# A change to a kernel

A Trainium2 kernel in raw Bass. Each change is traced through the code before it is run; then its result is given, and at the end why.

## The inputs

From the reference program:

~~~python
D_MODEL = 2048
BATCH = 1
SEQ = 256
DEPTH = 1
DEC_BATCH = 8
DEC_SEQ = 1
PAST_LEN = 2048
PAGE_SIZE = 128
A_HEADS = 12
A_HD = 64
A_W = A_HEADS * A_HD
BRANCHES = ((128, 1), (512, 4), (2048, 16))
MAX_WIN = max(w for w, _ in BRANCHES)
A_SCALE = A_HD ** -0.5
NUM_BUCKETS = 32
MAX_DISTANCE = MAX_WIN
POOL_WINDOWS = (2, 4, 8, 16)
POOL_G = len(POOL_WINDOWS)
POOL_W = D_MODEL - A_W
POOL_C = POOL_W // POOL_G
POOL_HIST = max(POOL_WINDOWS) - 1
IN_W = 3 * A_W + POOL_W
N_MEM = 256
X_HEADS = 4
X_HD = 128
X_W = X_HEADS * X_HD
X_SCALE = X_HD ** -0.5
N_GROUPS = 4
E_PER_GROUP = 8
N_EXPERTS = N_GROUPS * E_PER_GROUP
TOP_K = 2
D_EXPERT = 512
MOE_BLOCK = 128
EPS = 1e-6
kernel_name = "hymba_dilated_pool_hmoe_step"
~~~

The reference program's inputs, by name, type and shape:

~~~text
x_prompt: float32 [1, 256, 2048]
x_sample: float32 [8, 1, 2048]
cache_win_k: float32 [1, 8, 2048, 12, 64]
cache_win_v: float32 [1, 8, 2048, 12, 64]
state_pool: float32 [1, 8, 15, 1280]
cache_mem_k: float32 [1, 8, 256, 4, 128]
cache_mem_v: float32 [1, 8, 256, 4, 128]
mem_prompt: float32 [1, 256, 2048]
rel_bias: float32 [32, 12]
norm_mix_g: float32 [1, 2048]
w_in: float32 [1, 2048, 3584]
q_norm_g: float32 [1, 64]
k_norm_g: float32 [1, 64]
pool_w: float32 [1, 4, 320, 320]
pool_scale: float32 [1, 1280]
w_out: float32 [1, 2048, 2048]
norm_cross_g: float32 [1, 2048]
norm_mem_g: float32 [1, 2048]
w_cq: float32 [1, 2048, 512]
w_ck: float32 [1, 2048, 512]
w_cv: float32 [1, 2048, 512]
cq_norm_g: float32 [1, 128]
ck_norm_g: float32 [1, 128]
w_co: float32 [1, 512, 2048]
norm_ffn_g: float32 [1, 2048]
w_rg: float32 [1, 2048, 4]
b_rg: float32 [1, 4]
w_re: float32 [1, 2048, 32]
b_re: float32 [1, 32]
w_e_gate: float32 [1, 32, 2048, 512]
w_e_up: float32 [1, 32, 2048, 512]
w_e_down: float32 [1, 32, 512, 2048]
~~~

## The kernel

This version passes the check below. Parts that the changes do not touch are left out, as marked.

~~~python
from contextlib import ExitStack
import math
import numpy as np
import concourse.bass as bass
from concourse import mybir
F32 = mybir.dt.float32
I32 = mybir.dt.int32
U32 = mybir.dt.uint32
ALU = mybir.AluOpType
ACT = mybir.ActivationFunctionType
AX = mybir.AxisListType
P = 128
D = 2048
KT = D // P
SEQ = 256
PT = SEQ // P
NB = 8
TOK = SEQ + NB
H, HD = 12, 64
AW = H * HD
POOL_WINDOWS = (2, 4, 8, 16)
PG, PC = 4, 320
PW = PG * PC
HIST = 15
IN_W = 3 * AW + PW
NCH = IN_W // 512
WB = 2048
NM = 256
XH, XD = 4, 128
XW = XH * XD
NG, EG = 4, 8
NE = NG * EG
# ... lines 33 to 35 left out
BLK = 32
OVB = 2 * TOK // BLK
NBLK = NE + OVB
NBUCKET, MAXD = 32, 2048
# ... lines 40 to 50 left out
        mult = sum(1 for w, s in BRANCHES if 0 <= d <= w and d % s == 0)
# ... lines 52 to 59 left out
NDEC = sum(DEC_ROWS)
DEC_DIST = ([P - r for r in range(P)] + [512 - 4 * r for r in range(96)] + [0] + [2048 - 16 * r for r in range(96)])
VG = 3
# ... lines 63 to 70 left out
NCORR = sum(n for _, _, n in CORR)
CONST_W = dict(ident=P, tri=P, moe=NE + NE + 3 + OVB + BLK, corr=NCORR, pools=PG * NB, flip=P, hmask=VC, sel=VG * NB,
               ohp=384, ohs=NDEC)
# ... lines 74 to 79 left out
def constants():
# ... lines 81 to 94 left out
    for g, lo, n in CORR:
        part("corr")[:, lo:lo + n] = POOL_WINDOWS[g] / (1.0 + np.arange(n))
    ps = part("pools").reshape(P, PG, NB)
    for g, w in enumerate(POOL_WINDOWS):
        for b in range(NB):
            ps[b * HIST + HIST - (w - 1):b * HIST + HIST, g, b] = 1.0 / w
    for g in range(VG):
        for b in range(NB):
            for hh in range(4):
                part("hmask")[32 * g + 4 * b + hh, HD * hh:HD * hh + HD] = 1.0
                part("sel")[32 * g + 4 * b + hh, NB * g + b] = 1.0
# ... lines 106 to 115 stand in the diff
           + ["kT"] * KT + ["rsum"] + ["qsum"] * 4 + ["xturn"] * 2 + ["xval", "xsturn", "xturn", "xval", "xsvals", "xturn", "xval",
                                                              "xsturned", "xval"])
def nth(order, name, j=0):
    return [i for i, x in enumerate(order) if x == name][j] + 1
def hybrid_decoder_layer(nc, a):
    with ExitStack() as ctx:
        def sem(name):
            return ctx.enter_context(nc.semaphore(name))
# ... lines 124 to 127 left out
        ring = sb("ring", [P, 3, 8192])
        xT = sb("xT", [P, KT, TOK])
        hreg = sb("hreg", [P, KT * TOK])
        Z = sb("Z", [P, 12576])
        qkm = sb("qkm", [P, 4096])
        ident = sb("ident", [P, P])
        tri = sb("tri", [P, P])
# ... lines 135 to 137 left out
        moec = sb("moec", [P, 2 * NE + 3 + OVB + BLK])
        poolsc = sb("poolsc", [P, PG, NB])
        corr = sb("corr", [P, NCORR])
        sel = sb("sel", [P, VG * NB])
        gT = sb("gT", [P, NGAIN])
        gE = sb("gE", [P, KT])
        gqk = sb("gqk", [P, 2, HD])
        gck = sb("gck", [P, 1, XD])
        st = sb("st", [P, 160])
        rbc = sb("rbc", [P, TOK])
        wr = sb("wr", [P, KT, 36])
        b36 = sb("b36", [P, 36])
# ... lines 150 to 157 left out
        dg = Z[:, 10368:10752].rearrange("p (t n) -> p t n", t=3)
        hmT = slot2[:, 0:KT * NM].rearrange("p (k t) -> p k t", k=KT)
        rb = psm[:, 0, 0:H]
        rbs = psm[:, 0, 16:144].rearrange("p (i h) -> p i h", i=4)
        bias = slot2[:, 4608:4608 + H * SEQ].rearrange("p (h j) -> p h j", h=H)
        bias_flat = slot2[:, 4608:4608 + H * SEQ]
        biasS = slot2[:, 7680:7680 + NDEC]
        flip = slot2[:, 8192 - P:8192]
        hankel = qkm[:, 0:H * SEQ]
        ohp = qkm[:, 0:384]
        ohs = qkm[:, 384:384 + NDEC]
# ... lines 169 to 172 left out
        mk = Z[:, 10752:11776].rearrange("p (t n) -> p t n", t=2)
# ... lines 174 to 195 left out
        CK, CV, IN0 = 0, 1, 2
        POOLW = IN0 + NCH
        WOUT = POOLW + 1
        CQ, CO = WOUT + 4, WOUT + 5
# ... lines 200 to 243 left out
        first_landed, const_landed = sem("first_landed"), sem("const_landed")
        x_landed = [sem(f"x_landed{i}") for i in range(3)]
        mem_landed = [sem("mem_landed0"), sem("mem_landed1")]
        w_landed = [sem("w_landed0"), sem("w_landed1")]
        v_filled, v_freed = sem("v_filled"), sem("v_freed")
        a_filled, a_freed = sem("a_filled"), sem("a_freed")
        dve_seq = sem("dve_seq")
        squared, mean_ready, root_ready = sem("squared"), sem("mean_ready"), sem("root_ready")
        scales_ready, diag_ready = sem("scales_ready"), sem("diag_ready")
        h_ready = sem("h_ready")
        zeros_ready, pads_ready = sem("zeros_ready"), sem("pads_ready")
        brow_stored, bias_landed = sem("brow_stored"), sem("bias_landed")
        qk_normed, mk_normed = sem("qk_normed"), sem("mk_normed")
        sample_stored, keys_stored, rows_stored, stored = sem("sample_stored"), sem("keys_stored"), sem("rows_stored"), sem("stored")
        copied = sem("copied")
        biased, exped, probs_ready = sem("biased"), sem("exped"), sem("probs_ready")
        state_landed, hmask_landed = sem("state_landed"), sem("hmask_landed")
        key_landed = [sem(f"key_landed{i}") for i in range(2)]
        val_landed = [sem(f"val_landed{i}") for i in range(3)]
        keys_used, vals_used = sem("keys_used"), sem("vals_used")
        s_biased, s_exped, s_probs = sem("s_biased"), sem("s_exped"), sem("s_probs")
        pvals_zero = sem("pvals_zero")
# ... lines 266 to 283 left out
        gu_landed, gu_used = [sem("gu_landed0"), sem("gu_landed1")], [sem("gu_used0"), sem("gu_used1")]
# ... lines 285 to 291 left out
        def cc(name, p=P):
            lo, hi = CONST_AT[name]
            return cdr[0:p, lo:hi]
        def wk(i):
            return ring[:, i % 2, :].rearrange("p (k n) -> p k n", k=KT)
        def piece_landed(eng, i):
            eng.wait_ge(w_landed[i % 2], 16 * (i // 2 + 1))
        def v_at(name, j=0):
            return nth(V_ORDER, name, j)
        def a_at(name, j=0):
            return nth(A_ORDER, name, j)
        N_FIRST, N_CONST = 7, 18
        SQ_OUT, SQ_CQ, SQ_CO = 10, 10 + KT, 14 + KT
        def piece_used(eng, i):
            if i in (CK, CV):
                eng.wait_ge(v_filled, v_at(("ck", "cv")[i]))
            elif i < IN0 + 4:
                eng.wait_ge(v_filled, v_at("in", i - IN0))
            elif i < POOLW:
                eng.wait_ge(a_filled, a_at("u", 4 * (i - IN0 - 4) + 1))
            elif i == POOLW:
                eng.wait_ge(a_filled, a_at("map", UT - 1))
            elif i < CQ:
                eng.wait_ge(v_filled, v_at("out", 4 * (i - WOUT) + 3))
            elif i == CQ:
                eng.wait_ge(v_filled, v_at("cq", 3))
# ... lines 318 to 325 left out
        def _(sp):
            def big(i):
                if i >= 2:
                    piece_used(sp, i - 2)
                dst = wk(i)
                if IN0 <= i < POOLW:
                    n = i - IN0
                    src = a["w_in"][0][:, 512 * n:512 * n + 512].rearrange("(k p) n -> p k n", p=P)
                elif i == POOLW:
                    dst, src = pw, a["pool_w"][0].rearrange("g c d -> (g c) d").rearrange("(k p) d -> p k d", p=P)
                elif WOUT <= i < CQ:
                    n = i - WOUT
                    src = a["w_out"][0][:, 512 * n:512 * n + 512].rearrange("(k p) n -> p k n", p=P)
                else:
                    src = a[{CK: "w_ck", CV: "w_cv", CQ: "w_cq", CO: "w_co"}[i]][0].rearrange("(k p) n -> p k n", p=P)
                    if i == CO:
                        dst = ring[:, i % 2, :].rearrange("p (k n) -> p k n", k=XH)
                sp.dma_start(dst, src).then_inc(w_landed[i % 2], 16)
            sp.dma_start(ident[:], cc("ident")).then_inc(first_landed, 16)
            for i, g in enumerate(("norm_mix_g", "norm_mem_g", "norm_cross_g", "norm_ffn_g")):
                sp.dma_start(grow[KT * i:KT * i + KT], a[g][0].rearrange("(k p) -> k p", p=P)).then_inc(first_landed, 16)
            sp.dma_start(grow[4 * KT:4 * KT + UT], a["pool_scale"][0].rearrange("(k p) -> k p", p=P)).then_inc(first_landed, 16)
# ... lines 348 to 369 stand in the diff
            sp.dma_start(b36[:, NG:36], a["b_re"].to_broadcast([P, NE])).then_inc(router_landed, 16)
            sp.wait_ge(v_freed, v_at("bias", 0))
            sp.dma_start(bias_dram[:, :], brow[0:H, :]).then_inc(brow_stored, 16)
            sp.wait_ge(brow_stored, 16)
            sp.wait_ge(v_freed, v_at("bias", 1))
            sp.dma_start(hankel.rearrange("p (h j) -> p h j", h=H),
                         bass.AP(tensor=bias_dram.tensor, offset=0, ap=[[1, P], [384, H], [1, SEQ]]))\
                .then_inc(bias_landed, 16)
            big(IN0)
            big(IN0 + 1)
            sp.wait_ge(mk_normed, 3)
            sp.dma_start(a["mem_k_prompt"][0, 0].rearrange("(t p) h e -> p t (h e)", p=P), mk).then_inc(mem_stored, 16)
# ... lines 382 to 392 left out
            sp.wait_ge(a_freed, a_at("sin", 4))
            sp.wait_ge(v_freed, v_at("in", 4))
            for dst, src in ((a["win_v_prompt"][0, 0].rearrange("(t p) h e -> p t (h e)", p=P), z[:, 0:2, 2 * AW:3 * AW]),
                             (a["win_v_sample"][0, :, WB - 1].rearrange("b h e -> b (h e)"), z[0:NB, 2, 2 * AW:3 * AW])):
                sp.dma_start(dst, src).then_inc(rows_stored, 16)
            big(IN0 + 6)
            big(POOLW)
            sp.dma_start(state[0:NB * HIST, :], a["state_pool"][0].rearrange("b s n -> (b s) n")).then_inc(state_landed, 16)
            sp.wait_ge(v_filled, v_at("score", 11))
            sp.dma_start(hmask, cc("hmask")).then_inc(hmask_landed, 16)
            big(WOUT)
            sp.wait_ge(a_freed, a_at("uout", 3))
            for lo, n, r in ((0, AW, 32), (AW, PW - AW, 64)):
                rows = z[r:r + 32, 2, 2 * AW:2 * AW + n]
                sp.dma_start(a["pool_prompt"][0, 0, :, lo:lo + n], rows[32 - NB - HIST:32 - NB]).then_inc(rows_stored, 16)
                sp.dma_start(a["pool_sample"][0, :, HIST - 1, lo:lo + n], rows[32 - NB:32]).then_inc(rows_stored, 16)
            for i in range(WOUT + 1, CO + 1):
                big(i)
            def gate_up(i, e, half):
                for m in range(2):
                    w = a[("w_e_gate", "w_e_up")[m]][0]
                    src = w[e] if isinstance(i, int) else w[bass.ds(e, 1)].rearrange("o k n -> (o k) n")
                    sp.dma_start(ring[:, half, 4096 * m:4096 * m + 4096].rearrange("p (k n) -> p k n", k=8),
                                 src.rearrange("(p k) n -> p k n", k=KT)[:, 8 * half:8 * half + 8, :])\
                        .then_inc(gu_landed[half], 16)
            def down(i, e):
                src = a["w_e_down"][0][e] if isinstance(i, int) else a["w_e_down"][0][bass.ds(e, 1)].rearrange("o k n -> (o k) n")
# ... lines 420 to 430 left out
            sp.wait_ge(v_filled, v_at("xsscore"))
            down(0, 0)
            sp.wait_ge(a_filled, a_at("xval", 3))
# ... lines 434 to 447 left out
            for t in range(3):
                sp.wait_ge(x_final, t + 1)
                if t < 2:
                    sp.dma_start(a["y_prompt"][0, t * P:(t + 1) * P, :], x3[:, t, :]).then_inc(stored, 16)
                else:
                    sp.dma_start(a["y_sample"][:, 0], x3[0:NB, 2, :]).then_inc(stored, 16)
            sp.wait_ge(stored, 3 * 16)
            sp.wait_ge(copied, (2 * NB + 1) * 16)
            sp.wait_ge(sample_stored, 2 * 16)
            sp.wait_ge(keys_stored, 16)
            sp.wait_ge(rows_stored, 6 * 16)
# ... lines 459 to 469 stand in the diff
                pool.dma_start(buf[0:96, 1], c[WB - 512:WB - P].rearrange("(r q) n -> r q n", q=4)[:, 0]).then_inc(landed, 16)
                pool.dma_start(buf[0:96, 2], c[0:1536].rearrange("(r q) n -> r q n", q=16)[:, 0]).then_inc(landed, 16)
                pool.dma_start(buf[96:97, 1], new).then_inc(landed, 16)
            def key_rows(b):
                if b >= 2:
                    pool.wait_ge(keys_used, b - 1)
                window_rows(0, b, kbuf[b % 2], key_landed[b % 2],
                            a["win_k_sample"][0, b, WB - 1:WB].rearrange("s h e -> s (h e)"))
                pool.dma_start(qrep[:, b % 2], qs_dram[b:b + 1, :].to_broadcast([P, AW])).then_inc(key_landed[b % 2], 16)
            def value_rows(b):
                if b >= 3:
                    pool.wait_ge(vals_used, b - 2)
                window_rows(1, b, vbuf[b % 3], val_landed[b % 3], z[b:b + 1, 2, 2 * AW:3 * AW])
# ... lines 483 to 505 stand in the diff
                value_rows(b)
            pool.wait_ge(v_filled, v_at("score", 11))
            value_rows(2)
            for b in range(3, NB):
                value_rows(b)
            pool.dma_start(a["pool_sample"][0, :, 0:HIST - 1], a["state_pool"][0, :, 1:HIST]).then_inc(copied, 16)
            pool.wait_ge(v_freed, v_at("svals"))
            for b in range(2):
# ... lines 514 to 522 stand in the diff
                pool.wait_ge(a_filled, a_at("kT", 2 * b - 3))
# ... lines 524 to 543 stand in the diff
            mm = nc.tensor.matmul
            turn = nc.tensor.transpose
            def vbank(name):
                nonlocal nv
                if nv >= 4:
                    pe.wait_ge(v_freed, nv - 3)
                assert nv >= len(V_ORDER) or V_ORDER[nv] == name, (nv, name, V_ORDER[nv])
                nv += 1
                return VB[(nv - 1) % 4]
            def abank(name):
                nonlocal na
                if na >= 4:
                    pe.wait_ge(a_freed, na - 3)
                assert A_ORDER[na] == name, (na, name, A_ORDER[na])
                na += 1
                return AB[(na - 1) % 4]
            def all_emptied():
                pe.wait_ge(v_freed, nv)
                pe.wait_ge(a_freed, na)
            def project(xt, w, tile, bk, filled, n=512):
                for k in range(KT):
                    last = mm(bk[:, 0:n], xt[:, k, tile * P:tile * P + P], w[:, k, 0:n], start=(k == 0), stop=(k == KT - 1))
                last.then_inc(filled, 1)
            def project_sample(w, bk, n):
                for k in range(KT):
                    for c in range(4):
                        last = mm(bk[32 * c:32 * c + NB, 0:n], hT[:, k, SEQ:TOK], w[:, k, n * c:n * c + n],
                                  start=(k == 0), stop=(k == KT - 1))
                last.then_inc(a_filled, 1)
            pe.wait_ge(first_landed, 16 * N_FIRST)
            turn(vbank("gains")[:, 0:NGAIN], grow, ident[0:NGAIN, 0:NGAIN]).then_inc(v_filled, 1)
            for t in range(2):
                pe.wait_ge(mem_landed[t], 16)
            for j in range(8):
                bk = vbank("mem")
                for i in range(2):
# ... lines 580 to 585 stand in the diff
                bk = abank("x")
                for t in range(2):
                    turn(bk[:, P * t:P * t + P], xraw[:, t, P * k:P * k + P], ident[:])
                turn(bk[:, SEQ:TOK], xraw[0:NB, 2, P * k:P * k + P], ident[0:NB, 0:NB]).then_inc(a_filled, 1)
            pe.wait_ge(const_landed, 16 * N_CONST)
            pe.wait_ge(zeros_ready, 2)
            bk = vbank("bias")
            mm(bk[0:H, 0:384], rb[0:33], ohp[0:33, :], start=True, stop=True).then_inc(v_filled, 1)
            bk = vbank("bias")
            mm(bk[:, 0:NDEC], rbs[0:33].rearrange("p i h -> p (i h)"), ohs[0:33, :], start=True, stop=True)\
                .then_inc(v_filled, 1)
            pe.wait_ge(diag_ready, 1)
            bk = vbank("scale")
            for t in range(3):
# ... lines 600 to 609 stand in the diff
                for j in range(2):
                    for t in range(2):
                        last = turn(bk[:, P * (2 * j + t):P * (2 * j + t) + P],
                                    mk[:, t, P * (2 * pair + j):P * (2 * pair + j) + P], ident[:])
                last.then_inc(a_filled, 1)
            pe.wait_ge(h_ready, KT)
            for n in range(5):
                width = 512 if n < 4 else 256
                piece_landed(pe, IN0 + n)
# ... lines 619 to 621 left out
                if n == 1:
                    pe.wait_ge(bias_landed, 16)
                    for f in range(6):
                        mm(vbank("flip")[:, :], flip, hankel[:, 512 * f:512 * f + 512], start=True, stop=True)\
                            .then_inc(v_filled, 1)
            def channels(j):
# ... lines 628 to 634 left out
                last.then_inc(a_filled, 1)
            def channel_rows(first, end):
                pe.wait_ge(a_freed, a_at("u", end - 1))
# ... lines 638 to 640 left out
                last.then_inc(a_filled, 1)
            def turn_queries_keys():
                pe.wait_ge(qk_normed, 3)
                for s in range(2):
                    for pair in range(0, PAIRS, 2):
# ... lines 646 to 650 left out
                        last.then_inc(a_filled, 1)
            def score(p):
                if p == 0:
                    pe.wait_ge(a_freed, a_at("qk", 5))
                banks = [vbank("score"), vbank("score")]
                for lo, rows, n in ((0, slice(0, P), P), (P, slice(P, SEQ), SEQ)):
                    for i in range(2):
                        r = slice(64 * i, 64 * i + 64)
                        last = mm(banks[i][:, lo:lo + n], qkT[r, 0, p, rows], qkT[r, 1, p, 0:n], start=True, stop=True)
                        if lo:
                            last.then_inc(v_filled, 1)
            def turn_probs(p):
                pe.wait_ge(probs_ready, p + 1)
                for i in range(2):
# ... lines 665 to 667 left out
                    last.then_inc(a_filled, 1)
            def value(p):
                pe.wait_ge(a_freed, a_at("turn", 2 * p + 1))
# ... lines 671 to 675 left out
                last.then_inc(a_filled, 1)
# ... lines 677 to 705 left out
            for hf in range(2):
# ... lines 707 to 709 left out
                last.then_inc(v_filled, 1)
# ... lines 711 to 713 left out
            for hf in range(2):
# ... lines 715 to 718 left out
                last.then_inc(a_filled, 1)
# ... lines 720 to 730 left out
            last.then_inc(v_filled, 1)
            def pool_map(kt):
# ... lines 733 to 746 left out
                last.then_inc(a_filled, 1)
            pe.wait_ge(a_freed, a_at("sturn", 1))
            sv = vbank("svals")
            for b in range(NB):
# ... lines 751 to 755 left out
                last.then_inc(vals_used if b < NB - 1 else v_filled, 1)
# ... lines 757 to 759 left out
            pe.wait_ge(v_freed, v_at("svals"))
# ... lines 761 to 763 left out
            last.then_inc(a_filled, 1)
            for o in range(KT):
# ... lines 766 to 769 left out
                for i, k in enumerate([*range(PAIRS, KT), *range(PAIRS)]):
                    if o == 0 and k == PAIRS:
                        pe.wait_ge(a_freed, a_at("map", UT - 1))
                    if o == 0 and k == 0:
                        pe.wait_ge(a_freed, a_at("sel"))
                    last = mm(bk[:, 0:TOK], w[:, k, :], mix(k), start=(i == 0), stop=(i == KT - 1))
                last.then_inc(v_filled, 1)
# ... lines 777 to 782 left out
                last.then_inc(a_filled, 1)
            pe.wait_ge(acc_done, KT - 1)
            mm(abank("rsum")[:, 0:TOK], ones[:], acc, start=True, stop=True).then_inc(a_filled, 1)
            piece_landed(pe, CQ)
            def cross_query(h):
# ... lines 788 to 792 left out
                last.then_inc(v_filled, 1)
            def query_sum(h):
                pe.wait_ge(squared, SQ_CQ + h + 1)
                mm(abank("qsum")[:, 0:TOK], ones[:], sqq[h % 2], start=True, stop=True).then_inc(a_filled, 1)
# ... lines 797 to 831 left out
            pe.wait_ge(a_freed, a_at("kT", KT - 1))
# ... lines 833 to 836 left out
            last.then_inc(v_filled, 1)
# ... lines 838 to 843 left out
            last.then_inc(a_filled, 1)
            cross_turn(2)
            cross_value(1)
            pe.wait_ge(a_freed, a_at("xsturn"))
# ... lines 848 to 854 left out
            last.then_inc(a_filled, 1)
            cross_turn(3)
            cross_value(2)
            pe.wait_ge(a_freed, a_at("xsvals"))
            turn(abank("xsturned")[:, 0:P], osb, ident[:]).then_inc(a_filled, 1)
# ... lines 860 to 894 left out
            last.then_inc(v_filled, 1)
# ... lines 896 to 900 left out
            last.then_inc(v_filled, 1)
# ... lines 902 to 906 left out
            mm(bk[:, 0:96], tri[:], pairs, start=False, stop=True).then_inc(v_filled, 1)
            pe.wait_ge(over_cols_ready, 1)
            bk = vbank("over")
            mm(bk[:, 0:NE], ones[0:NE, :], rt[0:NE, 224:256], start=True, stop=True).then_inc(v_filled, 1)
# ... lines 911 to 956 left out
            def expert(i):
# ... lines 958 to 961 left out
                for half in range(2):
                    pe.wait_ge(gu_landed[half], 32 * (i + 1))
# ... lines 964 to 973 left out
                nc.tensor.transpose(pb[2][:, 0:P], hid, ident[:]).then_inc(hidT_filled, 1)
# ... lines 975 to 1009 left out
        def _(act):
            na = nroot = nsq = 0
            copy = nc.scalar.copy
            def filled(name):
                nonlocal na
                assert A_ORDER[na] == name, (na, name, A_ORDER[na])
                na += 1
                act.wait_ge(a_filled, na)
# ... lines 1018 to 1023 stand in the diff
                nc.scalar.activation(out, src, ACT.Square, **kw).then_inc(squared, 1)
            def roots(src, dst):
                nonlocal nroot
                nroot += 1
                act.wait_ge(mean_ready, nroot)
                nc.scalar.activation(dst, src, ACT.Sqrt).then_inc(root_ready, 1)
            def head_squares(rows, t, n, width, dump, heads):
                square(dump[0:n, 0:width], rows[0:n, t, 0:width])
                roots(st[0:n, 32:32 + heads], st[0:n, 64:64 + heads])
            act.wait_ge(zeros_ready, 2)
# ... lines 1034 to 1056 stand in the diff
                width = 512 if n < 4 else 256
                if n == 3:
                    act.wait_ge(a_freed, na)
                    act.wait_ge(v_freed, v_at("in", 2))
                    for done, t in enumerate((2, 0, 1)):
                        if done:
# ... lines 1063 to 1074 stand in the diff
                    r, lo = (32, 2 * AW + P * j) if j < 6 else (64, 2 * AW + P * (j - 6))
                    last = copy(z[r:r + 32, 2, lo:lo + P], bk[0:32, P * (j - first):P * (j - first) + P])
                freed(last)
            def exps(p):
                act.wait_ge(biased, p + 1)
                for i in range(2):
                    q = 4 * (p % 2) + 2 * i
                    for j, (lo, hi) in enumerate(((0, P), (P, 3 * P))):
# ... lines 1083 to 1130 left out
            for hf in range(2):
                bk = filled("sturn")
                for t, n in enumerate(DEC_ROWS):
                    src = bk[0:n, P * t:P * t + P].rearrange("p (i x) -> p i x", i=4)[:, :, 0:H].rearrange("p i (g s) -> p i g s", g=VG)
# ... lines 1135 to 1138 left out
            for j in range(UT):
                freed(nc.scalar.mul(mixP[:, j, :], filled("map")[:, 0:TOK], gT[:, 4 * KT + j:4 * KT + j + 1]))
            freed(copy(z[:, :, 0:2 * TOK].rearrange("p g (i t) -> p g i t", i=2)[:, :, :, SEQ:TOK],
                       filled("sel")[:, 0:2 * VG * NB].rearrange("p (i g b) -> p g i b", i=2, g=VG)))
            def tile_square(o, added, at, base):
                act.wait_ge(added, at)
                if o >= 3:
                    act.wait_ge(acc_done, base + o - 2)
# ... lines 1147 to 1152 stand in the diff
            root_of("rsum", rbc[:], D)
            def query_square(h):
                act.wait_ge(v_filled, v_at("cq", h))
                square(sqq[h % 2], VB[(v_at("cq", h) - 1) % 4][:, 0:TOK])
            def query_root(h):
                if h:
                    act.wait_ge(q_ready, h)
                root_of("qsum", rq, XD)
            def cross_exps(h):
                act.wait_ge(biased, PAIRS + h + 1)
                bk, q = VB[(v_at("xscore", h) - 1) % 4], 4 * (h % 2)
                for j in range(2):
                    last = nc.scalar.activation(xprb[:, h % 2, NM * j:NM * j + NM], bk[:, NM * j:NM * j + NM], ACT.Exp,
                                                bias=st[:, 96 + q + j:97 + q + j], scale=-1.0, accum_out=st[:, 104 + q + j:105 + q + j])
                last.then_inc(exped, 1)
            def cross_turned(h):
                freed(copy(xprT[:, h % 2, :], filled("xturn")[:, :]))
            def cross_value(h):
# ... lines 1171 to 1176 stand in the diff
            query_square(3)
            query_root(2)
            query_root(3)
            cross_exps(0)
# ... lines 1181 to 1186 left out
            nc.scalar.activation(xps, VB[(v_at("xsscore") - 1) % 4][:, 0:NM], ACT.Exp, bias=st[:, 112:113], scale=-1.0,
# ... lines 1188 to 1190 left out
            act.wait_ge(own_zero, 1)
            for t in range(2):
                last = copy(p_flat[:, t, :, 0:NB * NB:NB + 1], bk[:, t, :, 0:NB])
            freed(last)
# ... lines 1195 to 1200 stand in the diff
            cross_value(3)
            assert na == len(A_ORDER)
            def rows_back(j):
                for t in range(3):
                    n = P if t < 2 else NB
                    act.wait_ge(back_filled, 3 * j + t + 1)
# ... lines 1207 to 1218 stand in the diff
                n = P if t < 2 else NB
                nc.scalar.mul(xn[0:n, t, :].rearrange("p (k m) -> p k m", k=KT), x3[0:n, t, :].rearrange("p (m k) -> p k m", k=KT),
                              st[0:n, 9 + t:10 + t]).then_inc(xn_ready, 1)
            act.wait_ge(exp_in, 1)
# ... lines 1223 to 1225 left out
            def rows_out(i):
                act.wait_ge(xe_filled, i + 1)
                nc.scalar.copy(xe, pb[0][:, :]).then_inc(xe_ready, 1)
            def expert(i):
                act.wait_ge(gu_used[1], i + 1)
                nc.scalar.activation(ge, pb[1][:, 0:P], ACT.Exp, scale=-1.0).then_inc(gate_exp, 1)
                act.wait_ge(hidT_filled, i + 1)
                nc.scalar.copy(aT, pb[2][:, 0:P]).then_inc(hidT_ready, 1)
                rows_out(i + 1)
                act.wait_ge(gt_filled, i + 1)
                nc.scalar.copy(GT, pb[2][:, 0:TOK]).then_inc(gt_ready, 1)
                act.wait_ge(dn_used, i + 1)
                nc.scalar.copy(yo, pb[3][:, :]).then_inc(yo_ready, 1)
# ... lines 1239 to 1246 left out
        def _(dve):
            nv = nseq = nroot = nsq = 0
            V = nc.vector
            TT = V.tensor_tensor
            def filled(name=None):
                nonlocal nv
                assert name is None or V_ORDER[nv] == name, (nv, name, V_ORDER[nv])
                nv += 1
                dve.wait_ge(v_filled, nv)
                return VB[(nv - 1) % 4]
            def freed(ins):
                ins.then_inc(v_freed, 1)
# ... lines 1259 to 1267 left out
            def mean_root(sums, mean, root, inv, n):
                V.tensor_scalar(mean, sums, 1.0 / n, EPS, ALU.mult, ALU.add).then_inc(mean_ready, 1)
                rooted()
                link(V.reciprocal(inv, root))
            def head_norm(rows, t, n, heads, width, squares, gains, done):
                nonlocal nsq
                nsq += 1
                dve.wait_ge(squared, nsq)
# ... lines 1276 to 1289 left out
            V.memset(rbs[0:32].rearrange("p i h -> p (i h)"), 0.0).then_inc(zeros_ready, 1)
# ... lines 1291 to 1294 left out
            V.memset(rb[32:33], 1.0)
            link(V.memset(rbs[32:33].rearrange("p i h -> p (i h)"), 1.0))
            dve.nop().then_inc(zeros_ready, 1)
            freed(V.tensor_copy(gT[:], filled("gains")[:, 0:NGAIN]))
            dve.wait_ge(v_freed, nv)
            link(V.tensor_scalar(gT[:, NGAIN - 1:NGAIN], gT[:, NGAIN - 1:NGAIN], -XD ** -0.5, None, ALU.mult))
# ... lines 1301 to 1325 stand in the diff
            dve.wait_ge(v_freed, nv)
            dve.wait_ge(a_freed, a_at("cv"))
            dve.nop().then_inc(mk_normed, 1)
            V.memset(kbuf[0][96:P, 1:3], 0.0)
            V.memset(kbuf[1][96:P, 1:3], 0.0).then_inc(pads_ready, 1)
            def project(n, width=512):
                freed(V.tensor_copy(z[:, 1, 512 * n:512 * n + width], filled("in")[:, 0:width]))
# ... lines 1333 to 1341 left out
                freed(V.tensor_scalar(bias_flat[:, 512 * f:512 * f + 512], filled("flip")[:, :], -1.0, None, ALU.mult))
            project(2)
            dve.wait_ge(v_freed, nv)
            dve.wait_ge(a_freed, a_at("sin", 2))
# ... lines 1346 to 1352 left out
            def enter(p):
                if p >= 2:
                    dve.wait_ge(a_filled, a_at("turn", 2 * (p - 2) + 1))
# ... lines 1356 to 1361 left out
                dve.wait_ge(v_freed, nv)
                dve.nop().then_inc(biased, 1)
            def normalise(p):
# ... lines 1365 to 1372 left out
                dve.nop().then_inc(probs_ready, 1)
            S0, S1 = sums[:, 0], sums[:, 1]
            def pool_sums(tiles, levels, only_last=None):
                j0, n = tiles[0], len(tiles)
                link(TT(S0[:, 0:n, 1:UC], uT[:, j0:j0 + n, 1:UC], uT[:, j0:j0 + n, 0:UC - 1], ALU.add))
                for lv in range(1, levels):
                    src, dst = (S0, S1) if lv % 2 else (S1, S0)
# ... lines 1380 to 1391 left out
            dve.wait_ge(a_freed, a_at("qk", 5))
            for p in range(5):
# ... lines 1394 to 1396 left out
                if p == 4:
                    dve.wait_ge(a_freed, a_at("u", 2))
                    dve.wait_ge(a_filled, a_at("uout", 0))
# ... lines 1400 to 1406 left out
            for hf in range(2):
                bk = filled("sscore")
                freed(V.tensor_tensor_reduce(psm[:, hf, :], bk[:, 0:NDEC], biasS, 1.0, -3 * NEG, ALU.add, ALU.min, st[:, 112 + hf:113 + hf]))
                dve.wait_ge(v_freed, nv)
                dve.nop().then_inc(s_biased, 1)
            dve.wait_ge(a_filled, a_at("uout", 1))
# ... lines 1413 to 1418 left out
            dve.wait_ge(a_freed, a_at("u", 7))
            dve.wait_ge(a_filled, a_at("uout", 2))
# ... lines 1421 to 1424 left out
            dve.wait_ge(a_filled, a_at("val", 5))
# ... lines 1426 to 1434 left out
            dve.wait_ge(v_freed, nv)
            dve.nop().then_inc(pooled, 1)
            pool_sums((8, 9), 4)
            pool_mean(3, 0, P, 8, 0, 2)
            dve.nop().then_inc(pooled, 1)
# ... lines 1440 to 1442 left out
            TT(wr[:], wr[:], gT[:, 3 * KT:4 * KT].unsqueeze(2).to_broadcast([P, KT, 36]), ALU.mult).then_inc(wr_scaled, 1)
            def add_squares(o, base, done):
                dve.wait_ge(squared, base + o + 1)
# ... lines 1446 to 1449 left out
            for o in range(KT):
                freed(TT(xT[:, o, :], filled("out")[:, 0:TOK], xT[:, o, :], ALU.add))
                if o == 2:
                    dve.wait_ge(a_filled, a_at("sel"))
# ... lines 1454 to 1458 left out
            dve.wait_ge(a_freed, a_at("rsum"))
            link(V.reciprocal(rbc[:], rbc[:]))
            scaled_rows(2)
            def query_norm(h):
                bk = filled("cq")
                dve.wait_ge(a_freed, a_at("qsum", h))
# ... lines 1465 to 1467 left out
                dve.wait_ge(v_freed, nv)
                dve.nop().then_inc(q_ready, 1)
            def cross_least(h):
                dve.wait_ge(v_filled, v_at("xscore", h))
# ... lines 1472 to 1476 left out
            def cross_normalise(h):
# ... lines 1478 to 1483 left out
                dve.nop().then_inc(v_freed, 1)
# ... lines 1485 to 1495 left out
            V.tensor_copy(q_flat[:, :, 0:NB * NB:NB + 1], xqT[:, :, SEQ:TOK]).then_inc(qown_ready, 1)
# ... lines 1497 to 1501 left out
            dve.wait_ge(v_filled, v_at("xsscore"))
            V.tensor_reduce(st[:, 112:113], VB[(v_at("xsscore") - 1) % 4][:, 0:NM], AX.X, ALU.min).then_inc(s_biased, 1)
# ... lines 1504 to 1507 left out
            dve.nop().then_inc(v_freed, 1)
            V.tensor_scalar(xps, xps, st[:, 122:123], None, ALU.mult).then_inc(s_probs, 1)
            for o in range(KT):
                dve.wait_ge(co_filled, o + 1)
                TT(xT[:, o, :], pb[o % 4][:, 0:TOK], xT[:, o, :], ALU.add).then_inc(co_added, 1)
# ... lines 1513 to 1696 left out
~~~

## The check

Each version is built for the chip and then run in the instruction-level simulator with its race detector on. The run must end, and the outputs must be finite and agree with the reference within bounds. A version can fail by a data race, a semaphore race, a deadlock, NaN or inf, wrong values, a read of memory that it has not written, or a refusal by the build. The simulator fills memory that was never written with NaN and refuses most reads of bytes that still belong to an earlier tile.

## Change 1, to the kernel above

~~~diff
--- before.py
+++ after.py
@@ -106,10 +106,10 @@
     part("ohp")[0:NBUCKET + 1] = bias_columns([255 - v for v in range(384)])
     part("ohs")[0:NBUCKET + 1] = bias_columns(DEC_DIST)
     return c
-V_ORDER = (["gains"] + ["mem"] * 8 + ["bias"] * 2 + ["scale"] + ["ck", "cv", "in", "in"] + ["flip"] * 6 + ["in"] * 3
+V_ORDER = (["gains"] + ["mem"] * 8 + ["ck"] + ["bias"] * 2 + ["scale"] + ["cv", "in", "in"] + ["flip"] * 6 + ["in"] * 3
            + ["score"] * 12 + ["sscore"] * 2 + ["state", "svals"] + ["out"] * KT + ["cq"] * 4 + ["xscore"] * 4
            + ["xsscore", "ssum", "logits", "pos", "over"])
-A_ORDER = (["x"] * 16 + ["ck", "cv"] + ["mk"] * 2 + ["in", "sin"] * 5
+A_ORDER = (["ck"] + ["x"] * 16 + ["cv"] + ["mk"] * 2 + ["in", "sin"] * 5
            + ["u"] + ["qk"] * 6 + ["u", "u"] + ["turn"] * 2 + ["u", "uout", "val"] + ["turn"] * 2
            + ["u", "val"] + ["turn"] * 2 + ["u", "uout", "val"] + ["turn"] * 2 + ["u", "val"] + ["turn"] * 2
            + ["u", "val"] + ["turn"] * 2 + ["u", "uout", "val"] + ["sturn"] * 2 + ["u", "uout"] + ["map"] * UT + ["sel"]
@@ -348,22 +348,10 @@
             sp.dma_start(grow[4 * KT + UT:NGAIN], a["cq_norm_g"]).then_inc(first_landed, 16)
             for t in range(2):
                 sp.dma_start(memr[:, t], a["mem_prompt"][0, P * t:P * t + P]).then_inc(mem_landed[t], 16)
+            big(CK)
             for t in range(2):
                 sp.dma_start(xraw[:, t], a["x_prompt"][0, P * t:P * t + P]).then_inc(x_landed[t], 16)
             sp.dma_start(xraw[0:NB, 2], a["x_sample"][:, 0]).then_inc(x_landed[2], 16)
-            big(CK)
-            for dst, src in ((rb[0:NBUCKET], a["rel_bias"]), (ohp[0:33], cc("ohp", 33)), (ohs[0:33], cc("ohs", 33)),
-                             (tri[:], cc("tri")), (flip, cc("flip")), (moec[:], cc("moe")), (corr[:], cc("corr")),
-                             (poolsc[:].rearrange("p g b -> p (g b)"), cc("pools")), (sel[:], cc("sel"))):
-                sp.dma_start(dst, src).then_inc(const_landed, 16)
-            sp.wait_ge(zeros_ready, 1)
-            for i in range(4):
-                sp.dma_start(rbs[0:NBUCKET, i, 0:H], a["rel_bias"]).then_inc(const_landed, 16)
-            for i, g in enumerate(("q_norm_g", "k_norm_g")):
-                sp.dma_start(gqk[:, i, :], a[g].to_broadcast([P, HD])).then_inc(const_landed, 16)
-            sp.dma_start(gck[:, 0, :], a["ck_norm_g"].to_broadcast([P, XD])).then_inc(const_landed, 16)
-            sp.dma_start(b36[:, 0:NG], a["b_rg"].to_broadcast([P, NG])).then_inc(const_landed, 16)
-            sp.dma_start(gE[:], a["norm_ffn_g"][0].rearrange("(p k) -> p k", k=KT)).then_inc(const_landed, 16)
             big(CV)
             for w, lo, n in (("w_rg", 0, NG), ("w_re", NG, NE)):
                 sp.dma_start(wr[:, :, lo:lo + n], a[w][0].rearrange("(k p) n -> p k n", p=P)).then_inc(router_landed, 16)
@@ -459,11 +447,6 @@
             sp.wait_ge(mem_stored, 2 * 16)
         @block.gpsimd
         def _(pool):
-            def cache_copy(i):
-                b, kv = i // 2, i % 2
-                src = a[("cache_win_k", "cache_win_v")[kv]][0, b, 1:WB].rearrange("s h e -> (s h e)")
-                dst = a[("win_k_sample", "win_v_sample")[kv]][0, b, 0:WB - 1].rearrange("s h e -> (s h e)")
-                pool.dma_start(dst.rearrange("(p f) -> p f", p=96), src.rearrange("(p f) -> p f", p=96)).then_inc(copied, 16)
             def window_rows(kv, b, buf, landed, new):
                 c = a[("cache_win_k", "cache_win_v")[kv]][0, b].rearrange("s h e -> s (h e)")
                 pool.dma_start(buf[:, 0], c[WB - P:WB]).then_inc(landed, 16)
@@ -483,23 +466,25 @@
             def memory_rows(kv, b, buf, landed):
                 c = a[("cache_mem_k", "cache_mem_v")[kv]][0, b].rearrange("(t p) h e -> p t (h e)", p=P)
                 pool.dma_start(buf, c).then_inc(landed, 16)
-            for i in range(5):
-                piece_landed(pool, CV + i)
-                cache_copy(i)
+            for dst, src in ((rb[0:NBUCKET], a["rel_bias"]), (ohp[0:33], cc("ohp", 33)), (ohs[0:33], cc("ohs", 33)),
+                             (tri[:], cc("tri")), (flip, cc("flip")), (moec[:], cc("moe")), (corr[:], cc("corr")),
+                             (poolsc[:].rearrange("p g b -> p (g b)"), cc("pools")), (sel[:], cc("sel"))):
+                pool.dma_start(dst, src).then_inc(const_landed, 16)
+            pool.wait_ge(zeros_ready, 1)
+            for i in range(4):
+                pool.dma_start(rbs[0:NBUCKET, i, 0:H], a["rel_bias"]).then_inc(const_landed, 16)
+            for i, g in enumerate(("q_norm_g", "k_norm_g")):
+                pool.dma_start(gqk[:, i, :], a[g].to_broadcast([P, HD])).then_inc(const_landed, 16)
+            pool.dma_start(gck[:, 0, :], a["ck_norm_g"].to_broadcast([P, XD])).then_inc(const_landed, 16)
+            pool.dma_start(b36[:, 0:NG], a["b_rg"].to_broadcast([P, NG])).then_inc(const_landed, 16)
+            pool.dma_start(gE[:], a["norm_ffn_g"][0].rearrange("(p k) -> p k", k=KT)).then_inc(const_landed, 16)
             pool.wait_ge(pads_ready, 1)
             pool.wait_ge(mem_stored, 2 * 16)
             pool.wait_ge(sample_stored, 2 * 16)
             key_rows(0)
             key_rows(1)
-            piece_landed(pool, IN0 + 4)
-            cache_copy(5)
-            key_rows(2)
-            key_rows(3)
-            piece_landed(pool, IN0 + 5)
-            cache_copy(6)
-            for b in range(4, 7):
+            for b in range(2, NB):
                 key_rows(b)
-            key_rows(7)
             pool.wait_ge(a_freed, a_at("sin", 4))
             for b in range(2):
                 pool.wait_ge(keys_used, NB - 1 + b)
@@ -514,9 +499,6 @@
                 memory_rows(0, b, xk[b], xk_landed[b])
             for b in range(2):
                 memory_rows(1, b, xv[b], xv_landed)
-            piece_landed(pool, WOUT + 1)
-            cache_copy(7)
-            cache_copy(9)
             pool.wait_ge(a_filled, a_at("map", UT - 1))
             pool.wait_ge(rows_stored, 6 * 16)
             for b in range(2, NB):
@@ -524,20 +506,8 @@
                 memory_rows(0, b, xk[b % 2], xk_landed[b % 2])
                 if b < 7:
                     memory_rows(1, b, xv[b], xv_landed)
-                if b in (3, 5):
-                    piece_landed(pool, WOUT + (b + 1) // 2)
-                    cache_copy(9 + (b - 1) // 2)
-                    if b == 3:
-                        cache_copy(8)
             pool.wait_ge(v_filled, v_at("out", KT - 1))
             memory_rows(1, 7, xv[7], xv_landed)
-            piece_landed(pool, CQ)
-            cache_copy(12)
-            piece_landed(pool, CO)
-            cache_copy(13)
-            for i in range(14, 16):
-                pool.wait_ge(gu_landed[0], 32)
-                cache_copy(i)
         @block.tensor
         def _(pe):
             nv = na = 0
@@ -580,6 +550,11 @@
                     for t in range(2):
                         last = turn(bk[:, NM * i + P * t:NM * i + P * t + P], memr[:, t, P * (2 * j + i):P * (2 * j + i) + P], ident[:])
                 last.then_inc(v_filled, 1)
+            def memory(i, name):
+                piece_landed(pe, i)
+                project(hmT, wk(i), 0, abank(name), a_filled)
+                project(hmT, wk(i), 1, vbank(name), v_filled)
+            memory(CK, "ck")
             for t in range(3):
                 pe.wait_ge(x_landed[t], 16)
             for k in range(KT):
@@ -600,10 +575,7 @@
                 n = P if t < 2 else NB
                 last = mm(bk[:, P * t:P * t + n], ones[0:n, :], dg[0:n, t, 0:n], start=True, stop=True)
             last.then_inc(v_filled, 1)
-            for i, name in ((CK, "ck"), (CV, "cv")):
-                piece_landed(pe, i)
-                project(hmT, wk(i), 0, abank(name), a_filled)
-                project(hmT, wk(i), 1, vbank(name), v_filled)
+            memory(CV, "cv")
             pe.wait_ge(mk_normed, 2)
             for pair in range(2):
                 bk = abank("mk")
@@ -1018,6 +990,11 @@
                 return AB[(na - 1) % 4]
             def freed(ins):
                 ins.then_inc(a_freed, 1)
+            def cache_copy(i):
+                b, kv = i // 2, i % 2
+                src = a[("cache_win_k", "cache_win_v")[kv]][0, b, 1:WB].rearrange("s h e -> (s h e)")
+                dst = a[("win_k_sample", "win_v_sample")[kv]][0, b, 0:WB - 1].rearrange("s h e -> (s h e)")
+                act.dma_start(dst.rearrange("(p f) -> p f", p=96), src.rearrange("(p f) -> p f", p=96)).then_inc(copied, 16)
             def square(out, src, **kw):
                 nonlocal nsq
                 nsq += 1
@@ -1034,23 +1011,26 @@
             for t in range(2):
                 act.wait_ge(mem_landed[t], 16)
                 square(hreg[:, D * t:D * t + D], memr[:, t], accum_out=st[:, 12 + t:13 + t])
-            for k in range(KT):
-                freed(copy(xT[:, k, :], filled("x")[:, 0:TOK]))
+            roots(st[:, 15:17], st[:, 18:20])
             for t in range(3):
                 n = P if t < 2 else NB
+                act.wait_ge(x_landed[t], 16)
                 act.wait_ge(squared, nsq - 1)
                 square(hreg[0:n, D * (t % 2):D * (t % 2) + D], xraw[0:n, t], accum_out=st[0:n, t:t + 1])
-            roots(st[:, 15:17], st[:, 18:20])
             roots(st[:, 3:6], st[:, 6:9])
             act.wait_ge(scales_ready, 1)
             freed(nc.scalar.mul(mk[:, 0, :], filled("ck")[:, :], st[:, 21:22]))
-            act.wait_ge(a_freed, na)
+            cache_copy(0)
+            for k in range(KT):
+                freed(copy(xT[:, k, :], filled("x")[:, 0:TOK]))
+            act.wait_ge(a_freed, a_at("ck"))
             act.wait_ge(v_freed, v_at("ck"))
             for t in range(2):
                 if t:
                     act.wait_ge(mk_normed, t)
                 head_squares(mk, t, P, XW, msq, XH)
             freed(nc.scalar.mul(mv[:, 0, :], filled("cv")[:, :], st[:, 21:22]))
+            cache_copy(1)
             for pair in range(2):
                 freed(copy(mkT[:, 2 * pair:2 * pair + 2, :].rearrange("p j t -> p (j t)"), filled("mk")[:, :]))
             for n in range(5):
@@ -1063,12 +1043,15 @@
                             act.wait_ge(qk_normed, done)
                         head_squares(z, t, P if t < 2 else NB, 2 * AW, sq, 2 * H)
                 freed(copy(z[:, 0, 512 * n:512 * n + width], filled("in")[:, 0:width]))
+                cache_copy(2 + n)
                 bk, w = filled("sin"), width // 4
                 for c in range(4):
                     last = copy(z[0:NB, 2, 512 * n + w * c:512 * n + w * c + w], bk[32 * c:32 * c + NB, 0:w])
                 freed(last)
             def channels(j):
                 freed(copy(uT[:, j, PAD:UW], filled("u")[:, 0:TOK]))
+                if j == 6:
+                    cache_copy(7)
             def channel_rows(first, end):
                 bk = filled("uout")
                 for j in range(first, end):
@@ -1147,6 +1130,8 @@
                 square(acc if o == 0 else sqx[o % 2], xT[:, o, :])
             for o in range(KT):
                 tile_square(o, v_freed, v_at("out", o), 0)
+                if o in (2, 6, 10):
+                    cache_copy(8 + (o - 2) // 4)
                 freed(copy(KT8[:, o // 2, :, P * (o % 2):P * (o % 2) + P], filled("kT")[:, :].rearrange("p (h m) -> p h m", h=XH)))
             def root_of(name, dst, n):
                 freed(nc.scalar.activation(dst, filled(name)[:, 0:TOK], ACT.Sqrt, bias=st[:, 24:25], scale=1.0 / n))
@@ -1171,6 +1156,7 @@
                 freed(copy(oT[:, h, 0:SEQ], filled("xval")[:, 0:SEQ]))
             query_square(0)
             query_square(1)
+            cache_copy(11)
             query_root(0)
             query_square(2)
             query_root(1)
@@ -1195,6 +1181,7 @@
             cross_turned(2)
             cross_value(1)
             freed(copy(osb, filled("xsvals")[:, 0:XD]))
+            cache_copy(12)
             cross_turned(3)
             cross_value(2)
             freed(copy(oT[:, :, SEQ:TOK], filled("xsturned")[:, 0:P].rearrange("p (h c) -> p h c", h=XH)[:, :, 0:NB]))
@@ -1207,12 +1194,15 @@
                     copy(x3[0:n, t, 512 * j:512 * j + 512], pb[5 + t][0:n, :]).then_inc(back_copied, 1)
             for o in range(KT):
                 tile_square(o, co_added, o + 1, KT - 1)
+                if o in (5, 10):
+                    cache_copy(13 + o // 10)
                 if o >= 6 and o % 4 == 2:
                     rows_back((o - 6) // 4)
             act.wait_ge(logits_filled, 1)
             copy(LT, pb[4][0:36, 0:TOK]).then_inc(logits_copied, 1)
             roots(st[:, 3:6], st[:, 6:9])
             rows_back(3)
+            cache_copy(15)
             act.wait_ge(scale_ready, 1)
             act.wait_ge(back_copied, 12)
             for t in range(3):
@@ -1301,25 +1291,25 @@
             for j in range(8):
                 freed(TT(hmT[:, 2 * j:2 * j + 2, :], filled("mem")[:, :].rearrange("p (i t) -> p i t", i=2),
                          gT[:, KT + 2 * j:KT + 2 * j + 2].unsqueeze(2).to_broadcast([P, 2, NM]), ALU.mult))
+            dve.wait_ge(squared, 2)
+            mean_root(st[:, 12:14], st[:, 15:17], st[:, 18:20], st[:, 21:23], D)
+            dve.nop().then_inc(scales_ready, 1)
+            nsq = 5
+            dve.wait_ge(squared, nsq)
+            mean_root(st[:, 0:3], st[:, 3:6], st[:, 6:9], st[:, 9:12], D)
+            for t in range(3):
+                last = V.tensor_scalar(dg[:, t, :], ident[:], st[:, 9 + t:10 + t], None, ALU.mult)
+            last.then_inc(diag_ready, 1)
+            freed(V.tensor_scalar(mk[:, 1, :], filled("ck")[:, :], st[:, 22:23], None, ALU.mult))
             dve.wait_ge(const_landed, 16 * N_CONST)
             freed(V.tensor_copy(brow[0:H, :], filled("bias")[0:H, 0:384]))
             freed(V.tensor_scalar(biasS, filled("bias")[:, 0:NDEC], -1.0, None, ALU.mult))
             V.tensor_scalar(gqk[:, 0, :], gqk[:, 0, :], -HD ** -0.5, None, ALU.mult)
-            nsq = 5
-            dve.wait_ge(squared, nsq)
-            mean_root(st[:, 12:14], st[:, 15:17], st[:, 18:20], st[:, 21:23], D)
-            dve.nop().then_inc(scales_ready, 1)
-            mean_root(st[:, 0:3], st[:, 3:6], st[:, 6:9], st[:, 9:12], D)
-            for t in range(3):
-                last = V.tensor_scalar(dg[:, t, :], ident[:], st[:, 9 + t:10 + t], None, ALU.mult)
-            last.then_inc(diag_ready, 1)
             freed(V.tensor_copy(rbc[:], filled("scale")[:, 0:TOK]))
             dve.wait_ge(v_freed, nv)
             dve.wait_ge(a_freed, a_at("x", KT - 1))
             scaled_rows(0)
             V.memset(uT[:, :, 0:PAD], 0.0)
-            freed(V.tensor_scalar(mk[:, 1, :], filled("ck")[:, :], st[:, 22:23], None, ALU.mult))
-            dve.wait_ge(v_freed, nv)
             for t in range(2):
                 head_norm(mk, t, P, XH, XD, msq, gck, mk_normed)
             freed(V.tensor_scalar(mv[:, 1, :], filled("cv")[:, :], st[:, 22:23], None, ALU.mult))
~~~

### Trace

1. The hunks in order.
   - V_ORDER moves "ck" ahead of the two "bias" entries. A_ORDER puts "ck" ahead of the sixteen "x".
   - SP: `big(CK)` moves ahead of the xraw loads. The constant loads (const_landed) and the `zeros_ready` wait leave this queue.
   - Pool: `cache_copy` goes. The constant loads arrive, and `key_rows(2..7)` run without piece waits. Later cache copies and their waits are removed.
   - PE: new `memory(i, name)`. `memory(CK, "ck")` now runs right after the "mem" transposes (hmT, ring slot 0, one A bank, one V bank). `memory(CV, "cv")` stays after "scale".
   - ACT: `cache_copy` is issued there. Mem roots come before the x squares, x_landed waits are added, ck is scaled before the x copies, and the wait becomes `a_freed, a_at("ck")`.
   - DVE: mem scales, x scales, dg and mk[:,1] move ahead of const_landed. One `v_freed` wait goes.

2. Bank order. V_ORDER gives gains 1, mem 2..9, ck 10, bias 11 and 12, scale 13, cv 14. PE calls vbank as gains, mem x8, ck, bias, bias, scale, cv, and DVE's `filled` calls run in the same sequence. A_ORDER gives ck 1, x 2..17, cv 18. PE's abank and ACT's `filled` both follow that. The asserts hold.

3. Constant count. The moved loads number 9 + 4 + 2 + 1 + 1 + 1 = 18, which equals N_CONST. `pool.wait_ge(zeros_ready, 1)` still stands before the rbs loads, behind the DVE memset of rbs[0:32]. The SP router load writes b36[:, 4:36] and Pool writes b36[:, 0:4], so they are disjoint.

4. Does an early cycle form? PE x number 3 (na=4) needs a_freed 1, the ck scaling on ACT. That needs scales_ready, which needs squared 2 and the mem root. The root needs mean_ready 1 from DVE after the mem evacuations. PE's "mem" work precedes all of these. DVE's dg needs squared 5, and ACT's x squares need only x_landed and earlier squares. PE's "bias" waits for v_freed 7, and "cv" for v_freed 10, which DVE gives after mk[:,1]. No cycle shows.

5. Who orders hmT before `memory(CK, "ck")`? DVE writes it: `freed(TT(hmT[:, 2 * j:2 * j + 2, :], filled("mem")...` for j=0..7. With gains as v_freed 1, mem j gives v_freed j+2: j=0 gives 2, j=3 gives 5, j=7 gives 9. A reader of all sixteen chunks therefore needs v_freed 9 or something later from DVE.

6. PE's waits up to that point. In vbank, `if nv >= 4: pe.wait_ge(v_freed, nv - 3)`. gains uses nv=0. mem j uses nv=j+1: j=3 waits for 1, j=5 for 3, and j=7 (nv=8) for 5. The first_landed and mem_landed waits come from DMAs that wait on nothing of DVE. So when the last mem transpose issues, PE has observed v_freed 5, which covers hmT chunks 0..7.

7. The new block then runs `piece_landed(pe, i)`, which is w_landed[0] >= 16. That is incremented by the SP load of w_ck, and `big(0)` has no wait since i < 2. Next comes `project(hmT, wk(i), 0, abank(name), a_filled)`. abank has na=0, so no wait. project's loop reads `xt[:, k, 0:128]` for k=0..15:
   - k=0 reads chunk 0, covered by v_freed 2;
   - k=7 is covered by 5;
   - k=8 needs v_freed 6;
   - k=15 needs v_freed 9.

   No PE wait supplies 6..9 here. In the hunk the helper follows directly on `last.then_inc(v_filled, 1)` of the mem loop, so no omitted line lies between.

8. Does the second project repair it? `vbank(name)` has nv=9 and waits for v_freed 6. That comes after tile 0's matmuls and covers only chunks 0..9, so tile 1 still reads chunks 10..15 unordered. Indirect ordering is also absent: DVE's mem 7 write depends on PE's v_filled 9, which makes it later than PE's transposes, and nothing flows back before the matmuls. The Trainium skill's architecture page says the engines run independently and synchronise only through semaphores, so a slow weight DMA is timing and not an order.

9. Did the earlier placement have that edge? There, PE waited `diag_ready` 1 before ck, and DVE increments diag_ready after all eight hmT writes in its stream. Moving ck ahead of x and scale leaves that wait behind it.

10. Remaining places, briefly.
   - `act.wait_ge(a_freed, a_at("ck"))` is 1, the ck scaling of mk[:,0], and that is the row head_squares reads. hreg dumps are covered because the x roots waited mean_ready 2, after squared 5.
   - DVE's removed wait after ck is supplied by `dve.wait_ge(v_freed, nv)` after scale, with nv=13 covering 10.
   - ident in dg reaches DVE through PE's first_landed wait and v_filled 1.
   - The cache copies on ACT number 1 + 1 + 5 + 1 + 3 + 1 + 1 + 2 + 1 = 16, with indices 0..15 each once, matching (2*8+1) copied with the pool_sample copy.
   - The places of xraw, memr and msq are in left-out lines, so their overlap with mk is not decided here.

11. Weighing. The ck matmuls read hmT chunks 8..15 (and 10..15 for tile 1) with no ordering after DVE's writes. The missing order exists on every schedule even if the w_ck load usually lands later than the writes. The race detector should report that RAW pair first. Unwritten bytes could be met only if the weights landed very early. The forecast is a data race on hmT.

Verdict before the run: it fails with a data race (chance of passing: 4 in 100).

### Result

The version failed with a data race.

~~~text
RaceCondition: Single-core race (core 0)
READ(ring) without proper synchronization with prior op WRITE(ring) which is DVE instruction #14, but this READ is only synchronized with DVE instructions through #13.
Prior Instruction I-3612 : DVE TensorTensor wait:S[v_filled]>=6 out=[dt.float32@ring_set+18432:[[24576, 128], [1, 512]]] in=[dt.float32@pb1_set:[[512, 128], [1, 512]], dt.float32@gT_set+24:[[75, 128], [1, 2], [0, 256]]] op=AluOpType.mult  update:S[v_freed]++1
Current Instruction I-416 :  PE Matmult out=[dt.float32@pb4_set:[[512, 128], [1, 512]]] in=[dt.float32@ring_set+4096:[[24576, 128], [1, 512]], dt.float32@ring_set+18432:[[24576, 128], [1, 128]]] start_tensor_calc=False stop_tensor_calc=False tile_size=(128, 128) tile_position=(0, 0) 
~~~

## Trying a fix

Step 7 names this fault. DVE's `v_filled` 6 is mem j=4, writing hmT chunks 8 and 9; PE reads chunk 8 at ring 18432 (16384 + 8*256), with w_ck chunk 8 at 4096. The repair must supply `v_freed` 9, before `memory(CK, "ck")`.

~~~diff
--- before.py
+++ after.py
@@ -555,4 +555,5 @@
                 project(hmT, wk(i), 0, abank(name), a_filled)
                 project(hmT, wk(i), 1, vbank(name), v_filled)
+            pe.wait_ge(v_freed, v_at("mem", 7))
             memory(CK, "ck")
             for t in range(3):
~~~

`v_at("mem", 7)` is 9, so all sixteen chunks are written before either ck tile reads them; cv follows on the same queue. DVE reaches 9 from `v_filled` 9, which PE has already issued, so no cycle forms, and no count changes. The remaining risk is a fault hidden behind this one: the earlier mk writes against left-out placements, or the moved loads and cache copies. The printed orders argue against it. Chance of passing: 85 in 100.

The patched version stopped with an error in the simulator.

~~~text
RuntimeError: Attempt to update semaphore #130 copied in software dma but it must start at 0 and instead its value is 128
~~~

### A second try, on top of the first

The hmT race is gone: the run now gets beyond it and shows another fault that it hid. A software DMA, one issued by Pool, must find its semaphore at 0, but `copied` stood at 128. That is 8 * 16: the change moved `cache_copy` to ACT, and indices 0 to 7 had landed, the last issued in `channels(6)`. Pool kept one increment of `copied`, on the pool_sample copy, issued after `score` 11. Before the change every increment of `copied` came from Pool. The fault was set off by the new `act.dma_start` line. The repair must separate the two issuers. A semaphore of its own for Pool's copy keeps the cache copies on ACT and leaves each DMA's queue alone. SP's final wait then splits into 2 * NB * 16 on `copied` and 16 on the new one. `const_landed` moved whole to Pool, so it has no such mixture.

~~~diff
--- before.py
+++ after.py
@@ -257,4 +257,5 @@
         sample_stored, keys_stored, rows_stored, stored = sem("sample_stored"), sem("keys_stored"), sem("rows_stored"), sem("stored")
         copied = sem("copied")
+        history_copied = sem("history_copied")
         biased, exped, probs_ready = sem("biased"), sem("exped"), sem("probs_ready")
         state_landed, hmask_landed = sem("state_landed"), sem("hmask_landed")
@@ -441,5 +442,6 @@
                     sp.dma_start(a["y_sample"][:, 0], x3[0:NB, 2, :]).then_inc(stored, 16)
             sp.wait_ge(stored, 3 * 16)
-            sp.wait_ge(copied, (2 * NB + 1) * 16)
+            sp.wait_ge(copied, 2 * NB * 16)
+            sp.wait_ge(history_copied, 16)
             sp.wait_ge(sample_stored, 2 * 16)
             sp.wait_ge(keys_stored, 16)
@@ -494,5 +496,5 @@
             for b in range(3, NB):
                 value_rows(b)
-            pool.dma_start(a["pool_sample"][0, :, 0:HIST - 1], a["state_pool"][0, :, 1:HIST]).then_inc(copied, 16)
+            pool.dma_start(a["pool_sample"][0, :, 0:HIST - 1], a["state_pool"][0, :, 1:HIST]).then_inc(history_copied, 16)
             pool.wait_ge(v_freed, v_at("svals"))
             for b in range(2):
~~~

`history_copied` is at 0 when Pool's only increment of it is issued. ACT issues 16 cache copies, so `copied` ends at 256, which is exactly what SP awaits, and both kinds of copy are still awaited. One more semaphore must fit the 256 on the core, of which some are reserved, which is likely. The run had already reached Pool's copy after the scores, so the early reordering looks sound; the remaining risk lies in later memory rows whose old waits on weight pieces are gone. Chance of passing: 85 in 100.

The patched version passed the check.

The run confirms both edits together, in the simulator; the patched version was not run on a chip. It cures both faults. PE gives up starting ck's early chunks while DVE writes the last ones. ACT keeps the cache copies. "must find its semaphore at 0" is too broad: before the change, Pool's later copies raised a nonzero `copied`; the rule concerns the first software DMA on it. That the new semaphore would fit was a guess at left-out lines, borne out by the build.

## Why change 1 failed

The trace and the tries explain the hmT race rightly.

The deciding rule, that only semaphores order engines, is in the Trainium skill's architecture overview. A chip lacks this order too: stale chunks would give wrong numbers if the `w_ck` load landed before DVE finished. A load that lands later would hide this (not run).

The second fault has its own rule, in the Trainium skill's DMA page: a DMA semaphore is dedicated and must be 0 at its first DMA use. The simulator enforces this for a software DMA. In the passing kernel the printed increments of `copied` all came from Pool, starting with its first cache copy, so the value was 0 then. With the cache copies on ACT, Pool's first increment came only after theirs had begun. What a chip does with such a shared semaphore was not run.

The trace in hindsight. Steps 6 and 7 decided the first fault: PE had v_freed 5, and k=8 needs 6. Step 9 named the lost edge correctly.

Step 4 is false where it says "ACT's x squares need only x_landed and earlier squares". `roots(st[:, 15:17], st[:, 18:20])` stands before them and waits for mean_ready 1 from DVE. No cycle follows: for it DVE needs squared 2 and the filled "mem" banks, and PE fills those before "ck".

Step 10 counted `copied` correctly at 17 DMAs but did not examine that ACT and Pool now share it. That was the second fault, which the race hid, and the run after the first try shows that the wait on PE alone was not enough. The first try's "The printed orders argue against it" was wrong about the cache copies, since the printed lines let ACT raise `copied` before Pool's first increment. The overlap of xraw, memr and msq rested on left-out lines; the patched version was accepted with them, in the simulator.

To carry over. When a matmul group is moved earlier on PE, list the waits it used to stand behind and recount what the bank rotation alone guarantees. A wait of `nv - 3` on a four-bank ring leaves the latest evacuations, and the operand chunks they write, unordered. When DMAs move to another engine, check who else raises their semaphore: a total that still adds up does not make the sharing legal.
